# A change to a kernel

A Trainium2 kernel in Tile. Each change is traced through the code before it is run; then its result is given, and at the end why.

## The inputs

From the reference program:

~~~python
D_MODEL = 1024
BATCH = 1
SEQ = 1024
DEPTH = 1
NSA_HEADS = 8
NSA_KV_GROUPS = 2
NSA_HEAD_DIM = 64
CMP_BLOCK = 32
CMP_STRIDE = 16
CMP_HIDDEN = 128
SEL_BLOCK = 64
SEL_TOPK = 8
WINDOW = 512
Q_BLOCK = 128
GLA_HEADS = 4
GLA_DK = 64
GLA_DV = 128
GLA_CHUNK = 64
GLA_LOWRANK = 16
GLA_TAU = 16.0
D_FF = 2816
EPS = 1e-6
NEG_INF = -1e30
FORCE = 1e9
NSA_Q_W = NSA_HEADS * NSA_HEAD_DIM
NSA_KV_W = NSA_KV_GROUPS * NSA_HEAD_DIM
GLA_K_W = GLA_HEADS * GLA_DK
GLA_V_W = GLA_HEADS * GLA_DV
D_MIX = NSA_Q_W + GLA_V_W
IN_SPLITS = (NSA_Q_W, NSA_KV_W, NSA_KV_W, NSA_KV_W, NSA_KV_W, NSA_KV_W, NSA_KV_W, NSA_HEADS * 3, GLA_K_W, GLA_K_W, GLA_V_W, GLA_V_W, GLA_LOWRANK)
D_IN_PROJ = sum(IN_SPLITS)
kernel_name = 'nsa_gla_macaron_hybrid'
_drawn_inputs = setup_inputs
def setup_inputs(seed: int = 0) -> dict:
    key = jax.random.key(seed)
    ks = jax.random.split(key, 24)
    f32 = jnp.float32
    def nrm(k, shape, scale):
        return jax.random.normal(k, shape, f32) * scale
    def gain(k, n):
        return 1.0 + 0.02 * jax.random.normal(k, (DEPTH, n), f32)
    L = DEPTH
    return {
        'x': nrm(ks[0], (BATCH, SEQ, D_MODEL), 1.0),
        'ffn1_norm': gain(ks[1], D_MODEL),
        'ffn1_w_gate': nrm(ks[2], (L, D_MODEL, D_FF), D_MODEL ** -0.5),
        'ffn1_w_up': nrm(ks[3], (L, D_MODEL, D_FF), D_MODEL ** -0.5),
        'ffn1_w_down': nrm(ks[4], (L, D_FF, D_MODEL), D_FF ** -0.5),
        'mix_norm': gain(ks[5], D_MODEL),
        'w_in': nrm(ks[6], (L, D_MODEL, D_IN_PROJ), D_MODEL ** -0.5),
        'nsa_pe_k': nrm(ks[7], (L, CMP_BLOCK, NSA_HEAD_DIM), 0.02),
        'nsa_w1_k': nrm(ks[8], (L, CMP_BLOCK * NSA_HEAD_DIM, CMP_HIDDEN), (CMP_BLOCK * NSA_HEAD_DIM) ** -0.5),
        'nsa_w2_k': nrm(ks[9], (L, CMP_HIDDEN, NSA_HEAD_DIM), CMP_HIDDEN ** -0.5),
        'nsa_pe_v': nrm(ks[10], (L, CMP_BLOCK, NSA_HEAD_DIM), 0.02),
        'nsa_w1_v': nrm(ks[11], (L, CMP_BLOCK * NSA_HEAD_DIM, CMP_HIDDEN), (CMP_BLOCK * NSA_HEAD_DIM) ** -0.5),
        'nsa_w2_v': nrm(ks[12], (L, CMP_HIDDEN, NSA_HEAD_DIM), CMP_HIDDEN ** -0.5),
        'gla_w_a2': nrm(ks[13], (L, GLA_LOWRANK, GLA_K_W), GLA_LOWRANK ** -0.5),
        'gla_b_a': nrm(ks[14], (L, GLA_K_W), 0.1),
        'gla_norm': gain(ks[15], GLA_DV),
        'w_out': nrm(ks[16], (L, D_MIX, D_MODEL), D_MIX ** -0.5),
        'ffn2_norm': gain(ks[17], D_MODEL),
        'ffn2_w_gate': nrm(ks[18], (L, D_MODEL, D_FF), D_MODEL ** -0.5),
        'ffn2_w_up': nrm(ks[19], (L, D_MODEL, D_FF), D_MODEL ** -0.5),
        'ffn2_w_down': nrm(ks[20], (L, D_FF, D_MODEL), D_FF ** -0.5),
        'final_norm': 1.0 + 0.02 * jax.random.normal(ks[21], (D_MODEL,), f32),
    }
def setup_inputs(seed=0):
    import zlib
    import numpy as np
    out = dict(_drawn_inputs(seed))
    spreads = {}
    factors = {'ffn1_norm': 5.148,
     'mix_norm': 3.223,
     'nsa_pe_k': 200.0,
     'nsa_pe_v': 200.0,
     'gla_b_a': 3.404,
     'gla_norm': 21.069,
     'ffn2_norm': 29.276,
     'final_norm': 20.714}
    for name, (base, spread) in spreads.items():
        noise = np.random.default_rng([zlib.crc32(name.encode()), seed]).standard_normal(out[name].shape)
        drawn = base * np.exp(spread * noise) if base else spread * noise
        out[name] = __import__('jax').numpy.asarray(drawn.astype(out[name].dtype))
    for name, factor in factors.items():
        out[name] = (out[name] * factor).astype(out[name].dtype)
    return out
~~~

## The kernel

This version passes the check below. Parts that the changes do not touch are left out, as marked.

~~~python
from contextlib import ExitStack
import concourse.bass as bass
import concourse.tile as tile
from concourse import mybir
F32 = mybir.dt.float32
R32 = mybir.dt.float32r
BF = mybir.dt.bfloat16
I32 = mybir.dt.int32
AF = mybir.ActivationFunctionType
OP = mybir.AluOpType
AX = mybir.AxisListType
PSUM = bass.MemoryType.PSUM
D = 1024
T = 1024
# ... lines 15 to 21 left out
SCR = (3, 0)
# ... lines 23 to 25 left out
PRE, APART, DELAY, QUAD, LA, LB, LC, LD, SD, SE, AHEAD, QM, PA, PB, Y1, Y2, TB, CD, CE, CF, YY, WF, NY = 2, 8, 8, 2, 1, 2, 2, 3, 0, 2, 3, 0, 6, 6, 3, 1, 3, 0, 0, 0, 8, 5, 0
# ... lines 27 to 30 left out
class Layer:
    def __init__(self, ctx, tc, ins, out, dbg):
# ... lines 33 to 42 left out
        self.nt = pool("nt", 2)
# ... lines 44 to 52 left out
    def tick(self, n=1):
        for _ in range(n):
# ... lines 55 to 59 left out
            elif self.side:
                self.turn = True
                try:
                    next(self.side[0])
                except StopIteration:
                    self.side.pop(0)
# ... lines 66 to 70 left out
    def weight(self, i):
# ... lines 72 to 74 left out
        if any(w is self.wtile[i] for w, _ in self.wrest):
# ... lines 76 to 87 left out
    def open_slots(self, n, kind, side="left"):
        stack = ExitStack()
        new = []
        for i in range(n):
            pool = stack.enter_context(self.tc.tile_pool(name=f"{kind}{len(self.stacks)}_{i}", bufs=1, side=side))
# ... lines 93 to 95 left out
    def close_slots(self):
        stack, old = self.stacks.pop()
# ... lines 98 to 102 left out
    def take(self, kinds, name, dt=R32, shape=(128, 2, 512)):
# ... lines 104 to 110 left out
        raise ValueError(f"no slot for {name}")
    def free(self, *tiles):
        for t in tiles:
            self.vacant.append(self.home.pop(id(t))[1])
    def home_of(self, t):
        return self.home.get(id(t))
    def pairs(self, j):
        if self.ring[j] is None:
            self.ring[j] = []
            for _ in range(2):
                s = next(s for s in self.vacant if s[1] == self.ringkind)
# ... lines 122 to 140 left out
    def split(self, hi, lo, src):
        self.nc.scalar.activation(hi, src, AF.Copy)
        self.nc.vector.tensor_tensor(lo, src, hi.bitcast(F32), OP.subtract)
# ... lines 144 to 156 left out
    def fetch(self, n=1):
        for _ in range(n):
# ... lines 159 to 167 left out
            for j in range(2):
                self.nc.scalar.activation(w[j][:, 0], self.wraw[i][:, j * 512:j * 512 + 512], AF.Copy)
# ... lines 170 to 177 left out
    def squares(self, st, x, ts, k, eng, first="acc"):
        nc = self.nc
        n = st["n"] = st.get("n", 0) + 1
        if n == 1 and "acc" in st:
            sq = st["acc"]
        elif n == 1 and first == "acc":
            sq = self.nt.tile([128, 512], F32, name="acc", bufs=1)
        else:
            sq = self.nt.tile([128, 512], F32, name=first if n == 1 else "sq")
        sq = sq[:, :ts.stop - ts.start]
        nc.scalar.activation(sq, x[:, k, ts], AF.Square)
        st.setdefault("sums", []).append(sq)
        if len(st["sums"]) > 2:
            acc, prev, _ = st["sums"]
            eng.tensor_tensor(acc, acc, prev, OP.add)
            del st["sums"][1]
    def total(self, st, eng):
        acc, last = st["sums"]
        eng.tensor_tensor(acc, acc, last, OP.add)
        st["sums"] = [acc]
    def rms(self, st, bank=3):
        nc = self.nc
        sums = st["sums"]
        nt = sums[0].shape[1] // 128
        ss = (self.one_bank(bank) if isinstance(bank, int) else bank[0])[:, :nt]
        for i, sq in enumerate(sums):
            for tt in range(nt):
                nc.tensor.matmul(ss[:, tt:tt + 1], sq[:, tt * 128:tt * 128 + 128], self.ones, start=(i == 0 and tt == 0),
                                 stop=(i == len(sums) - 1 and tt == nt - 1), skip_group_check=True)
        yield
        v = self.small.tile([128, 4], F32, name="v")[:, :nt]
        nc.vector.tensor_scalar(v, ss, 1.0 / D, EPS, op0=OP.mult, op1=OP.add)
        r = self.small.tile([128, 4], F32, name="r")
        nc.gpsimd.tensor_tensor(r[:, :nt], v, self.mhalf[:, :nt], OP.pow)
        yield
        yield
        st["rb"] = (self.one_bank(bank) if isinstance(bank, int) else bank[1])[:, :nt * 128]
        for tt in range(nt):
            nc.tensor.matmul(st["rb"][:, tt * 128:tt * 128 + 128], r[:, tt:tt + 1].to_broadcast([128, 128]),
                             self.ident, start=(tt == 0), stop=(tt == nt - 1), skip_group_check=True)
        yield
    def norm(self, st, x, h, which, half, bank=3, inplace=False, wait=0, pace=1):
# ... lines 220 to 222 left out
        for _ in range(1 + wait):
# ... lines 224 to 226 left out
    def normed(self, rb, x, h, which, half, inplace=False, pace=1):
# ... lines 228 to 230 left out
        for k in range(KT + 2):
            if k > 1:
                lows.pop(0)()
            if k < KT:
                hf = x[:, k, ts] if inplace else self.nt.tile([128, 512], F32, name="hf")
                nc.vector.scalar_tensor_tensor(hf, x[:, k, ts], self.gains[:, which, k:k + 1], rb,
                                               op0=OP.mult, op1=OP.mult)
                lows.append(self.halve(h[half][k], hf))
            for _ in range(int((k + 1) * pace) - int(k * pace)):
                yield
    def halve(self, t, src):
        self.nc.scalar.activation(t[:, 0], src, AF.Copy)
        return lambda: self.nc.vector.tensor_tensor(t[:, 1], src, t[:, 0].bitcast(F32), OP.subtract)
    def lift(self, x, h, which, half, k):
# ... lines 245 to 247 left out
        nc.scalar.activation(hi, xk, AF.Copy, scale=gain)
        nc.vector.scalar_tensor_tensor(h[half][k][:, 1], xk, gain, hi.bitcast(F32), op0=OP.mult, op1=OP.subtract)
    def combine(self, x, B, std, pace=1):
        nc = self.nc
        lo, hi = slice(0, 512), slice(512, T)
# ... lines 253 to 259 left out
        for k in range(4):
            minus(x[:, k, lo], x[:, k, hi], x[:, k, lo])
# ... lines 262 to 264 left out
            minus(x[:, k + 4, hi], x[:, k + 4, hi], x[:, k, lo])
            yield from step()
        lows = []
        for name, k0, ts in (("T2", 4, hi), ("T3", 0, hi), ("T1", 0, lo), ("T4", 4, lo)):
            while self.room("TA") < (5 if self.pos[0] >= 8 * std - 2 else 9):
                self.reserve = 4 * (self.pos[0] >= 8 * std)
                if lows:
                    lows.pop(0)()
                yield
            self.reserve = 0
            t = [self.take("TA", name) for _ in range(4)]
            for k in range(4):
                if name == "T4":
                    minus(x[:, 4 + k, lo], x[:, 4 + k, lo], x[:, 4 + k, hi])
                    yield from step()
                if len(lows) == 2:
                    lows.pop(0)()
# ... lines 282 to 284 left out
        while lows:
            lows.pop(0)()
            yield from step()
    def ffn(self, w, B, rb, std, late, load, raws, hooks):
        nc = self.nc
        S, V, G, W, X, Y, Z, Q, L = [], {}, [], {}, {}, {}, {}, {}, {}
# ... lines 291 to 295 left out
        def stock():
            if not S:
                S.extend(self.take("TA", "S", F32) for _ in range(2))
            return S
        def sums(f, what):
            g, u = raws[f]
            a11, a12, a21, a22 = g[:, :512], g[:, 512:], u[:, :512], u[:, 512:]
            if what:
                V[f] = [self.take("RTA", "v", F32) for _ in range(2)]
            (s1, s2), (s3, s4) = [[t[:, i] for i in range(2)] for t in V[f]]
            for o, p, q, op in ((s1, a21, a22, OP.add), (s2, s1, a11, OP.subtract), (s3, a11, a21, OP.subtract)) \
# ... lines 307 to 313 left out
        def ready(f, q, kinds):
# ... lines 315 to 320 left out
            nc.scalar.activation(t[:, 0], a, AF.Copy)
            def low():
# ... lines 323 to 325 left out
                if q == "A22":
                    self.free(raws.pop(f)[1])
# ... lines 328 to 334 left out
        def product(f, q, b, bank, first, last, post=None, keep=False):
            def mm():
                for _ in range(999):
# ... lines 338 to 346 left out
                if not keep:
                    self.free(W.pop((f, q)))
            seq.append(((f, q), lambda kinds: ready(f, q, kinds), mm, post))
        def extra():
            if not G:
                G.extend(self.take("TA", "g", F32) for _ in range(2))
# ... lines 353 to 357 left out
        def sums2(f, t0, t1):
            if f < HK:
                if f >= std:
                    send(bd[1][f], t0)
                t = self.nt.tile([128, 512], F32, name="sq")
# ... lines 363 to 366 left out
            k, l = f - HK, L.pop(f)
            t = self.nt.tile([128, 512], F32, name="sq")
# ... lines 369 to 378 left out
        def plain(f, half):
            def gate():
                z, u = Q.pop((f, half))
                scale = None if half else rb()
                t0 = L[f][:, 0] if half else extra()[1][:, f % 2]
                t = self.nt.tile([128, 512], F32, name="acc", bufs=1) if half else t0
                if scale is not None:
                    z, u, p = *[self.nt.tile([128, 512], F32, name=n) for n in ("hf", "sq")], (z, u)
# ... lines 387 to 390 left out
                nc.vector.scalar_tensor_tensor(t, t, 1.0, z, op0=OP.add, op1=OP.mult)
                nc.vector.tensor_tensor(t, t, u, OP.mult)
                if half:
                    sums2(f, t0, t)
                    self.free(L.pop(f))
# ... lines 396 to 405 left out
            for m in range(2):
                for i in range(2):
                    product(f, f"A{m + 1}{i + 1}", f"{kind}{i + 1}{half + 1}", lambda m=m: bank(m), i == 0, i == 1,
                            (lambda: todo.append([late if half == 0 else 1, gate])) if m and i else None, half == 0)
        def snap(dst, src):
            nc.scalar.activation(dst, src, AF.Copy)
        def strassen(f):
# ... lines 413 to 421 left out
            def p1():
                st["a"] = self.nt.tile([128, 512], F32, name="hf")
                snap(st["a"], X[f])
            def p2():
                a = st["a"]
                t = st["t"] = extra()[1][:, f % 2]
                nc.vector.tensor_tensor(a, Z.pop(f), a, OP.add)
                nc.scalar.activation(t, a, AF.Tanh, scale=0.5)
                todo.append([0, lambda: nc.vector.scalar_tensor_tensor(t, t, 1.0, a, op0=OP.add, op1=OP.mult)])
            def p6():
                snap(extra()[0][:, 0], X[f])
            def p5():
                snap(G[0][:, 1], X[f])
                todo.append([0, lambda: nc.vector.tensor_tensor(G[0][:, 1], Y[f], G[0][:, 1], OP.add)])
            def p3():
                z = X.pop(f)
                t = st["t1"] = self.nt.tile([128, 512], F32, name="acc", bufs=1)
                nc.scalar.activation(t, z, AF.Tanh, scale=0.5)
                def more():
                    nc.vector.scalar_tensor_tensor(t, t, 1.0, z, op0=OP.add, op1=OP.mult)
                    nc.vector.tensor_tensor(t, t, G[0][:, 1], OP.mult)
                todo.append([0, more])
            def p4():
                t = st["t"]
                nc.vector.tensor_tensor(G[0][:, 0], Y.pop(f), G[0][:, 0], OP.add)
# ... lines 447 to 473 left out
        def stream(room, n=99):
            while loads and n and self.room("TA") > room and (len(have) < AHEAD2 or not room):
                key, srcs = loads.pop(0)
# ... lines 477 to 484 left out
        def used(key):
            uses[key] -= 1
            if not uses[key]:
                self.free(have.pop(key))
        a2, b2, s2 = {}, {}, {}
        def hi_lo(src, kinds, name):
            t = self.take(kinds, name)
            nc.scalar.activation(t[:, 0], src, AF.Copy)
            return t, lambda: minus(t[:, 1], src, t[:, 0].bitcast(F32))
        def ready2(q, k, kinds):
# ... lines 495 to 512 left out
            if q == 5:
                m = need(("M", k))
                nc.vector.tensor_tensor(s, m[:, 0], m[:, 1], OP.add)
# ... lines 516 to 533 left out
        def second(q, k):
# ... lines 535 to 546 left out
            def done(ks):
                for k in ks:
                    self.free(a2.pop((q, k)), b2.pop((q, k)))
            def store(j, cs=slice(0, 512)):
                ot, tc = og * 4 + j, slice(ts.start + cs.start, ts.start + cs.stop)
                nc.vector.scalar_tensor_tensor(x_[0][:, ot, tc], banks[one][j][:, cs], 0.25, x_[0][:, ot, tc],
                                               op0=OP.mult, op1=OP.add)
# ... lines 554 to 609 left out
        def step(i=None):
            n = at_[0]
            key, make = seq[n][:2]
            if make and key not in made:
# ... lines 614 to 620 left out
                made.add(key)
# ... lines 622 to 629 left out
        def go():
            for i, (key, _, mm, post) in enumerate(seq):
# ... lines 632 to 642 left out
                if key[0] == FT - 1 and key[1] in gone:
                    self.free(*B.pop(gone[key[1]]))
# ... lines 645 to 679 left out
    def gates_and_decays(self, gsT, gT, gates, la, wa, w3):
        nc = self.nc
        nc.scalar.activation(w3, wa, AF.Copy)
# ... lines 683 to 687 left out
        nc.vector.tensor_scalar(gates, gates, 0.5, 0.5, op0=OP.mult, op1=OP.add)
# ... lines 689 to 710 left out
    def gla(self, h, qk, la, gv, wr, og_dram, one, work):
# ... lines 712 to 760 left out
        def scores2(i, A, kp):
# ... lines 762 to 764 left out
            nc.scalar.activation(kt, kp, AF.Copy)
# ... lines 766 to 773 left out
        def inter(i, c, o, eb, kv):
# ... lines 775 to 780 left out
            if i < 7 or c == 0:
                for pr in range(2):
                    nc.vector.scalar_tensor_tensor(S[1 - c][:, pr], S[c][:, pr],
                                                   eb[:, pr, c * 64 + 63:c * 64 + 64], kv[:, c, pr],
                                                   op0=OP.mult, op1=OP.add)
        def finish(i, o, sg):
            og = self.nt.tile([128, 512], F32, name="acc", bufs=1).rearrange("p (h t) -> p h t", h=4)
# ... lines 788 to 790 left out
            nc.vector.tensor_reduce(ss, og, AX.X, OP.add)
            nc.vector.tensor_scalar(ss, ss, 4.0 / 128, 4.0 * EPS, op0=OP.mult, op1=OP.add)
            nc.gpsimd.tensor_tensor(ss, ss, self.mhalf, OP.pow)
            og = self.nt.tile([128, 512], F32, name="sq").rearrange("p (h t) -> p h t", h=4)
# ... lines 795 to 825 left out
        for i in range(8):
# ... lines 827 to 853 left out
            nc.vector.scalar_tensor_tensor(sg, sg, 1.0, p4, op0=OP.add, op1=OP.mult)
# ... lines 855 to 864 left out
    def compress(self, X, Kc, Vc, one):
# ... lines 866 to 868 left out
        W = []
# ... lines 870 to 875 left out
        def product(b):
            w1, _, pe = W[b]
# ... lines 878 to 882 left out
        for b, (w1, w2, pe) in enumerate(W):
# ... lines 884 to 886 left out
            nc.vector.tensor_reduce(pb, m.rearrange("p j h -> p h j"), AX.X, OP.add)
# ... lines 888 to 897 left out
            nc.vector.tensor_scalar(z, z, p[:, 128:129], None, op0=OP.add)
            u = one.tile([128, 126], F32, name="u")
            nc.vector.tensor_tensor(u, z, z, OP.mult)
            nc.vector.tensor_scalar(u, u, 0.044715, 1.0, op0=OP.mult, op1=OP.add)
# ... lines 902 to 904 left out
            nc.vector.scalar_tensor_tensor(u, u, 1.0, z, op0=OP.add, op1=OP.mult)
# ... lines 906 to 908 left out
            if b == 0:
                nc.tensor.matmul(p2[:64, :126], w2, u, start=True, stop=True)
                for g in range(2):
                    nc.scalar.activation(Kc[g * 64:g * 64 + 64, g, :63], p2[:64, g * 63:g * 63 + 63], AF.Copy,
                                         scale=0.5)
            else:
# ... lines 915 to 917 left out
                nc.scalar.activation(c[:63], p2[:63, :128], AF.Copy, scale=0.5)
                for g in range(2):
                    cg = c[:63, g * 64:g * 64 + 64]
                    hi = one.tile([64, 64], R32, name="hi")
                    nc.scalar.activation(hi[:63], cg, AF.Copy)
# ... lines 923 to 925 left out
    def queries(self, w, q0, h, Qfd, Q1d, K2, masks, st, early, start):
# ... lines 927 to 934 left out
        for r, half in [(0, 0), (0, 1)] + [(r, half) for half in HF for r in (1, 2, 3)]:
            p = self.fm(w + r, 128, h, half, 2 if half == HF[0] else 1) if r else q0[half]
            q = early() if (r, half ^ HF[0]) in EQ else st.tile([128, 4, 2, 128], R32, name="q")
            qf = self.nt.tile([128, 512], F32, name="hf")
            nc.scalar.activation(qf, p, AF.Copy, scale=0.125)
# ... lines 940 to 944 left out
            nc.sync.dma_start(Q1d[bs, :, :, r].rearrange("b s p t -> p (b s) t"),
                              q.bitcast(F32).rearrange("p b s t -> p (b s) t"))
            if 0 < r < 3 and half == HF[1]:
                self.later(1)
    def keys(self, w, h, K1, K2, V):
        nc = self.nc
        for b in range(2):
            for half in range(2):
                ts = slice(half * 512, half * 512 + 512)
                p = self.fm(w + 4 + b, 128, h, half, 1)
                for g in range(2):
                    pg = p[g * 64:g * 64 + 64]
                    nc.scalar.activation(K1[b, g][:64, ts], pg, AF.Copy)
                    hi = K1[b, g][:64, ts].bitcast(F32)
                    nc.scalar.activation(K1[b, g][64:, ts], hi, AF.Copy)
                    nc.vector.tensor_tensor(K2[b, g][:64, ts], pg, hi, OP.subtract)
            self.later(1)
        def multiply(p, j, i, ks=range(KT)):
            self.tm(p[:, i], w + 6, 256, h, 2 * j + i, ks, first=(i == 0), last=(i == 1))
        def store(p, j):
            for i in range(2):
                nc.scalar.activation(V[:, 2 * j + i, :, :64], p[:, i], AF.Copy)
                nc.vector.tensor_tensor(V[:, 2 * j + i, :, 64:], p[:, i],
                                        V[:, 2 * j + i, :, :64].bitcast(F32), OP.subtract)
        for j in range(4):
            p = self.bank().rearrange("p (i v d) -> p i v d", i=2, v=4)
            multiply(p, j, 0)
            multiply(p, j, 1, range(KT if j < 3 else 4))
            if j < 3:
                store(p, j)
        return lambda: multiply(p, 3, 1, range(4, 8)), lambda: store(p, 3)
    def compressed(self, b, Q, masks, scr, small, bank, out, pcd, seld):
        nc = self.nc
        cm, idb, cs = masks
        many = lambda t: t[:, :, None].to_broadcast([128, 8, 64])
        word = lambda i, n: small[:, i:i + n]
        p = scr[:, :512].rearrange("p (h n) -> p h n", h=8)
        nm, den, gc = word(0, 8), word(8, 8), word(16, 8)
        s = bank().rearrange("p (h n) -> p h n", h=8)
        nc.tensor.matmul(s, self.ident_r, Q[:, 1].bitcast(R32), start=True, stop=False,
                         skip_group_check=True)
        for r in range(4):
            nc.tensor.matmul(s[:, 2 * r:2 * r + 2], Q[:, 0, r * 128:r * 128 + 128], self.Kc, start=False, stop=(r == 3),
                             skip_group_check=True)
            if r % 2:
                yield
        nc.gpsimd.tensor_copy(gc.rearrange("p (r g) -> p r g", g=2),
                              self.gates[:, b, :24].rearrange("p (g r c) -> p r g c", g=2, r=4)[:, :, :, 0])
        yield "read"
        nc.vector.tensor_reduce(nm, s, AX.X, OP.max)
        nc.vector.tensor_tensor(p, s, many(nm), OP.subtract)
        yield
        yield
        nc.scalar.activation(p, p, AF.Exp)
        yield
        yield
        nc.vector.tensor_reduce(den, p, AX.X, OP.add)
        nc.vector.reciprocal(den, den)
        if b == 0:
            nc.vector.tensor_scalar(den, den, cs[:, 128:129], None, op0=OP.mult)
        if b < 4:
            nc.vector.tensor_tensor(den, den, gc, OP.mult)
        yield
        (nc.vector if b < 4 else nc.gpsimd).tensor_tensor(p, p, many(den), OP.mult)
        yield
        yield
        if b >= 4:
            t = scr[:, 512:768].rearrange("p (r g n) -> p r g n", r=2, g=2)
            pr = p.rearrange("p (r g) n -> p r g n", g=2)
            nc.gpsimd.tensor_tensor(t, pr[:, :2], pr[:, 2:], OP.add)
            ip = scr[:, 768:896].rearrange("p (g s f) -> p g s f", g=2, f=4)
            nc.gpsimd.tensor_tensor(ip.rearrange("p g s f -> p g (s f)"), t[:, 0], t[:, 1], OP.add)
            nc.gpsimd.tensor_tensor(p, p, many(gc), OP.mult)
            yield
            yield
            keep = cs[:, 0:64].rearrange("p (b s) -> p b s", b=4)
            add = cs[:, 64:128].rearrange("p (b s) -> p b s", b=4)
            im = word(32, 32).rearrange("p (g s) -> p g s", g=2)
            nc.vector.tensor_reduce(im, ip, AX.X, OP.add)
            nc.vector.tensor_tensor(im[:, :, 1:], im[:, :, 1:], ip[:, :, :15, 3], OP.add)
# ... lines 1025 to 1031 stand in the diff
            nc.tensor.transpose(pT[:, r * 128:r * 128 + 128],
                                p[:, 2 * r:2 * r + 2].rearrange("p g n -> p (g n)"), self.ident)
        if b >= 4:
            tri = cm[:, 256:512].rearrange("p (j i) -> p j i", i=16)[:, None].to_broadcast([128, 2, 16, 16])
            rk = word(64, 32).rearrange("p (g s) -> p g s", g=2)
            c1, c2 = [scr[:, o:o + 256].bitcast(BF).rearrange("p (g j i) -> p g j i", g=2, j=16) for o in (512, 768)]
            vi = im[:, :, None, :].to_broadcast([128, 2, 16, 16])
            vj = im[:, :, :, None].to_broadcast([128, 2, 16, 16])
            nc.vector.tensor_tensor(c1, vi, vj, OP.is_equal)
            nc.vector.tensor_tensor(c2, vi, vj, OP.is_gt)
            yield
            nc.vector.tensor_tensor(c1, c1, tri, OP.mult)
            nc.vector.tensor_tensor(c1, c1, c2, OP.add)
            yield
            nc.vector.tensor_reduce(rk, c1, AX.X, OP.add)
            sel = word(96, 32)
            nc.vector.tensor_scalar(sel.rearrange("p (s g) -> p g s", g=2), rk, 7.5, NEG, op0=OP.is_ge, op1=OP.mult)
        yield
        pt = out()
        f = scr[:, :512]
        nc.scalar.activation(f, pT, AF.Copy)
        yield
        nc.scalar.activation(pt[:, 0], f, AF.Copy)
        yield
        nc.gpsimd.tensor_tensor(pt[:, 1], f, pt[:, 0].bitcast(F32), OP.subtract)
        if b >= 4:
            for _ in range(Y1):
                yield
            sT = bank()[:32, :128]
            nc.tensor.transpose(sT, sel, self.ident)
            yield
            sv = scr[:32, 512:640]
            nc.scalar.activation(sv.bitcast(R32), sT, AF.Copy)
            nc.scalar.dma_start(seld[b - 4].rearrange("s g t -> (s g) t"), sv)
        yield
        yield
        nc.gpsimd.dma_start(pcd[b], pt.bitcast(F32))
    def braid(self, chains, apart, delay):
        chains, live, wait = list(chains), {}, 0
        for _ in range(delay):
            yield
        while chains or live:
            wait -= 1
            if chains and wait <= 0 and chains[0][0] not in live:
                slot, c = chains.pop(0)
                live[slot] = c
                wait = apart
            for slot in list(live):
                try:
                    next(live[slot])
                except StopIteration:
                    del live[slot]
            yield
    def products(self, b, br, rs, g, Q, K1, K2, masks):
        nc = self.nc
        idb, md, mw = masks[1], masks[0][:, :128], masks[0][:, 128:256]
        lo = max(0, b - 4) if br else 0
        n = (b + 1 - lo) * 128
        nr = len(rs)
        nch = 2 if n > 512 else 1
        w = n // nch
        s = self.pair()
        if nr == 4:
            s = s.rearrange("p c (i w) -> p (c i) w", i=2)
        per = 2 if nr == 4 else 1
        for i, r in enumerate(rs):
            for c in range(nch):
                k0 = lo * 128 + c * w
                for j, kk in enumerate((K1, K2)):
                    nc.tensor.matmul(s[:, i + c, :w], Q[:, j, r], kk[br, g][:, k0:k0 + w],
                                     start=(j == 0 and i % per == 0), stop=False, skip_group_check=True)
            spots = [(n - 128, md)]
            if br and b >= 4:
                spots.append((0, mw))
            for m0, m in spots:
                c = i + m0 // w
                o0 = m0 % w
                nc.tensor.matmul(s[:, c, o0:o0 + 128], idb, m, start=False, stop=(i % per == per - 1),
                                 skip_group_check=True)
        return lo, n, nch, s[:, :nr * nch, :w]
    def attention(self, queries, Q, pcd, K1, K2, V, og_dram, h0, masks, first, store):
        nc, tc, ins, gates, Vc = self.nc, self.tc, self.ins, self.gates, self.Vc
        with ExitStack() as ctx:
            pp = ctx.enter_context(tc.tile_pool(name="pp", bufs=PB))
            tp = ctx.enter_context(tc.tile_pool(name="tp", bufs=5))
            one = ctx.enter_context(tc.tile_pool(name="one", bufs=1))
            sp = ctx.enter_context(tc.tile_pool(name="sp", bufs=2))
            cnt = [0, 0]
            pp.tile([128, 640], F32, name="p", tag="p1")
            def soft(b, br, rs, g, Q):
                lo, n, nch, sv = first.pop(0) if first else self.products(b, br, rs, g, Q, K1, K2, masks)
                nr = len(rs)
                if nr * n > 640 or not br or b == 0:
                    p = pp.tile([128, 1024], F32, name="p", tag="p0", bufs=PA)
                else:
                    p = pp.tile([128, 640], F32, name="p", tag="p1")
                p = p[:, :nr * n].rearrange("p (r n) -> p r n", r=nr)
                den = sp.tile([128, 4], F32, name="den1", bufs=4)
                nm = sp.tile([128, 4], F32, name="nm1", bufs=4)
                def top():
                    if nr == 1:
                        nc.vector.tensor_reduce(nm[:, :1], sv, AX.XY, OP.max, negate=True)
                    else:
                        nc.vector.tensor_reduce(nm[:, :nr], sv, AX.X, OP.max, negate=True)
                def exp():
                    for i in range(nr):
                        nc.scalar.activation(p[:, i].rearrange("p (c w) -> p c w", c=nch), sv[:, i * nch:i * nch + nch],
                                             AF.Exp, bias=nm[:, i:i + 1], accum_out=den[:, i:i + 1])
                def scale():
                    rd = sp.tile([128, 4], F32, name="rd", bufs=4)
                    nc.vector.reciprocal(rd[:, :nr], den[:, :nr])
                    for i, r in enumerate(rs):
                        hd = g * 4 + r
                        gt = gates[:, b, hd * 3 + 1 + br:hd * 3 + 2 + br]
                        eng = nc.vector if b < SD or b < SE and i == 0 else nc.gpsimd
# ... lines 1147 to 1153 stand in the diff
                        return
                    late.pop(0)[1]()
            def tiles(b, br, g, P, st):
                lo, nk = P[0]["lo"], P[0]["nk"]
                heads = [p for u in P for p in u["p"]]
                def step(k):
                    cnt[0] += 1
                    t = self.one_bank((0, 1, 3)[cnt[0] % TB])
                    for r in range(4):
                        nc.tensor.transpose(t[:, r * 128:r * 128 + 128], heads[r][:, k * 128:k * 128 + 128],
                                            self.ident)
                    yield
                    pt = tp.tile([128, 2, 512], R32, name="pt", tag="pt")
                    if b < CF and k == 0:
                        nc.vector.tensor_copy(pt[:, 0], t)
                    else:
                        nc.scalar.activation(pt[:, 0], t, AF.Copy)
                    yield
                    nc.vector.tensor_tensor(pt[:, 1], t, pt[:, 0].bitcast(F32), OP.subtract)
                    def product():
                        if br and k == 0:
                            st["o", g] = self.one_bank(2)
                            mm(st["o", g], Vc[:, g], st["pc"][:, g], start=True, stop=False, skip_group_check=True)
                        o, v = st["o", g], V[:, lo + k, 2 * br + g]
                        last = not br and k == nk - 1
                        mm(o, v, pt[:, 0], start=False, stop=False, skip_group_check=True)
                        mm(o, v, pt[:, 1], start=False, stop=last, skip_group_check=True)
# ... lines 1181 to 1200 stand in the diff
                    nc.vector.tensor_copy(hi.bitcast(R32), lo)
                else:
                    nc.scalar.activation(hi.bitcast(R32), lo, AF.Copy)
                yield
                nc.gpsimd.tensor_tensor(lo.bitcast(R32), lo, hi, OP.subtract)
                half, ts = b // 4, slice(b % 4 * 128, b % 4 * 128 + 128)
                eng = nc.gpsimd if (b, g) == ORDER[-1] else nc.sync
                for s, t in enumerate((hi, lo)):
                    eng.dma_start(og_dram[half][g * 64:g * 64 + 64, s, 0:4, ts],
                                  t.rearrange("p (r t) -> p r t", r=4))
                stored[0] += half == 0
            ends, res = [], {}
            units = [(b, g, br, rs) for b, g in ORDER for br in (1, 0)
                     for rs in (((0, 1, 2, 3),) if b < QUAD else ((0, 1), (2, 3)) if b < 4 else ((0,), (1,), (2,), (3,)))]
            def step_ends():
                for _ in range(2 * len(ends) - 1):
                    if ends and next(ends[0][0], ends) is ends:
                        ends.pop(0)
            def first_half():
                if stored[0] == 8:
                    stored[0] = 0
                    for k in range(KT):
                        nc.sync.dma_start(h0[k].bitcast(F32), og_dram[0][:, :, k])
            def scores(n):
                if n >= len(units):
                    return None
                b, g, br, rs = units[n]
                if rs[0] == 0 and br:
                    i = ORDER.index((b, g)) + AHEAD
                    if i < 16:
                        Q[ORDER[i]] = queries(*ORDER[i])
                if rs[0] == 0 and br and b not in res:
                    pc = tp.tile([128, 2, 512], R32, name="pct", tag="pct", bufs=3)
                    for i in range(4):
                        nc.sync.dma_start(pc[i % 2 * 64:i % 2 * 64 + 64, i // 2].bitcast(F32),
                                          pcd[b, i // 2 * 64:i // 2 * 64 + 64, i % 2])
                    res[b] = {"pc": pc}
                return soft(b, br, rs, g, Q[b, g])
            work, done, prev, P = [], [], None, {}
            nxt = scores(0)
            for n, (b, g, br, rs) in enumerate(units):
                cur, slot[0] = nxt, n
                for d in done:
                    d[0] += 1
                if done and done[0][0] > (LA if b < QUAD else LB if b < 4 else LC if b == 4 else LD):
                    work += done.pop(0)[1]
                    quota, owed = max(len(work) * len(rs) / 4, QM), 0.5
                take = []
                if work:
                    owed += quota
                    take = [work.pop(0) for _ in range(min(int(owed), len(work)))]
                    owed -= len(take)
                cur["top"]()
                if prev:
                    prev["scale"]()
                for t in 2 * take[:2]:
                    next(t)
                cur["exp"]()
                if n == 1:
                    store()
                for t in take[:2]:
                    next(t)
                nxt = scores(n + 1)
                flush(2)
                for t in take[2:]:
                    for _ in range(3):
                        next(t)
                flush(2)
                prev = cur
                step_ends()
                P.setdefault((b, g, br), []).append(cur)
                if rs[-1] == 3:
                    done.append([0, tiles(b, br, g, P[b, g, br], res[b])])
                if (b, g, br, rs[0]) == (*ORDER[-2], 1, 0):
                    self.weights(self.wproj)
                    self.owed = 0
                    self.raws(0)
                if n == len(units) - WF:
                    self.fetch()
                elif n > len(units) - WF:
# ... lines 1281 to 1290 stand in the diff
                if len(work) - i < 5:
                    step_ends()
                first_half()
            flush()
        return step_ends, ends
    def mixer(self, x, h, w, free_x, new_x):
        nc, tc, ins = self.nc, self.tc, self.ins
        xs = self.xs
        Qfd = self.dram.tile([8, 128, 4, 128], F32, name="Qfd")
        Q1d = self.dram.tile([8, 2, 128, 4, 128], F32, name="Q1d")
        og = [self.dram.tile([128, 2, KT, 512], F32, name=f"og{i}") for i in range(2)]
        c0 = ExitStack()
        with ExitStack() as c2:
            gp = c2.enter_context(tc.tile_pool(name="gp", bufs=1))
            la = gp.tile([128, 8, 256], F32, name="la")
            qk = gp.tile([128, 4, T], F32, name="qk")
            with ExitStack() as c1:
                one = c1.enter_context(tc.tile_pool(name="one", bufs=1))
                gsT = one.tile([96, T], R32, name="gsT")
                gT = one.tile([32, T], F32, name="gT")
                unit = one.tile([64, 1], F32, name="unit")
                nc.gpsimd.dma_start(unit, ins["c_unit"])
                X = [one.tile([128, 2, 8, 64], F32, name=f"X{b}") for b in range(2)]
                def ev(i, half, p):
                    ts = slice(half * 512, half * 512 + 512)
                    if i == 0:
                        for o in (0, 64):
                            nc.scalar.activation(gsT[o:o + 32, ts], p[:32], AF.Identity, bias=unit[:32])
                        nc.scalar.activation(gT[:, ts], p[32:64], AF.Copy)
                        nc.vector.scalar_tensor_tensor(gsT[32:64, ts], p[:32], unit[:32], gsT[:32, ts].bitcast(F32),
                                                       op0=OP.add, op1=OP.subtract)
                    elif i > 2:
                        nc.scalar.activation(qk[:, i - 3, ts], p, AF.Copy, scale=0.125 if i < 5 else 1.0)
                    else:
                        p2 = p.rearrange("p (n j e) -> p n j e", j=8, e=2)
                        for g in range(2):
                            for e in range(2):
                                f = nc.vector.tensor_copy if e else nc.scalar.copy
                                f(X[i - 1][e * 64:e * 64 + 64, g, :, half * 32:half * 32 + 32]
                                  .rearrange("p j n -> p n j"), p2[g * 64:g * 64 + 64, :, :, e])
                for half in range(2):
                    if half:
                        self.drain()
                    for i in range(3 if half else 6):
                        ev(i, half, self.fm(w + i, 64 if i == 0 else 128, h, half))
                        if half:
                            self.later(1)
                free_x()
                mc = c0.enter_context(tc.tile_pool(name="mc", bufs=1, side="right"))
                gates = self.gates = mc.tile([128, 8, 32], F32, name="gates")
                Kc = self.Kc = mc.tile([128, 2, 64], F32, name="Kc")
                Vc = self.Vc = mc.tile([128, 2, 128], R32, name="Vc")
                cp = c1.enter_context(tc.tile_pool(name="cp", bufs=2))
                wa = cp.tile([96, 256], F32, name="wa", bufs=1)
                for o in (0, 32, 64):
                    nc.gpsimd.dma_start(wa[o:o + 32], ins["w_a2"])
                w3 = cp.tile([96, 256], R32, name="w3", bufs=1)
                comp = self.compress(X, Kc, Vc, cp)
                next(comp)
                next(comp)
                self.side.append(self.braid([(0, self.gates_and_decays(gsT, gT, gates, la, wa, w3)), (1, comp)], 4, 0))
                for i, half in ((3, 1), (4, 1), (5, 1), (6, 0), (6, 1)):
                    ev(i, half, self.fm(w + i, 128, h, half))
                    if half:
                        self.later(1)
                self.drain()
            gq = c2.enter_context(tc.tile_pool(name="gq", bufs=1))
            work = c2.enter_context(tc.tile_pool(name="work", bufs=2))
            gv = gq.tile([128, 8, 512], F32, name="gv")
            gla = self.gla(h, qk, la, gv, w + 11, og, gq, work)
            next(gla)
            for i in range(8):
                p = self.one_bank(i % 2)
                self.tm(p, w + 7, 512, h, i)
                nc.scalar.activation(gv[:, i], p, AF.Copy)
            self.later(4)
            self.drain()
            next(gla)
            q0 = []
            self.nbank = 2
            for half in range(2):
                q0.append(self.fm(w + 15, 128, h, half))
            for _ in gla:
                pass
        with ExitStack() as c3:
# ... lines 1376 to 1379 left out
            V = vp.tile([128, 8, 4, 128], R32, name="V")
# ... lines 1381 to 1414 left out
            def start(half):
# ... lines 1416 to 1420 left out
                else:
                    while due:
                        load(due.pop(0))
            def chain(n, slot):
                b = EARLY[n]
                while n not in Qf or slot > 1 and HF[1] not in there:
                    yield
                if not room:
                    words = self.nt.tile([128, 512], F32, name="acc", bufs=1)
                    pairs = [self.pair() for _ in range(2)]
                    room.extend([words, [pairs[0][:, 0], pairs[1][:, 0], self.one_bank(3), pairs[0][:, 1]], {}])
                if slot not in room[2]:
                    room[2][slot] = self.ring[SCR[slot // 2]][slot % 2][0].tile([128, 1024], F32, name="scr", tag="s")
                words, banks, scr = room
                c = self.compressed(
                    b, Qf[n], masks, scr[slot], words[:, slot * 128:slot * 128 + 128], lambda: banks[slot],
# ... lines 1437 to 1446 left out
            with tc.tile_pool(name="st", bufs=1, side="right") as st:
# ... lines 1448 to 1464 left out
            h = [[self.take("T", "h") for _ in range(KT)]]
            step_ends, ends = self.attention(queries, Q, pcd, K1, K2, V, og, h[0], masks, first, store)
# ... lines 1467 to 1469 left out
        h.append([self.take("A", "h") for _ in range(KT)])
# ... lines 1471 to 1476 left out
        while ends:
# ... lines 1478 to 1487 left out
    def run(self, ffn=True):
# ... lines 1489 to 1501 left out
        h = [[self.take("AT", "h") for _ in range(KT)] for _ in range(2)]
# ... lines 1503 to 1544 left out
        def first(std):
# ... lines 1546 to 1552 left out
            for half, t0 in enumerate((0, 24)):
                yield from until(t0)
                if half:
                    for _ in range(2):
                        next(rms[0])
                for k in range(KT):
                    if half and t0 + k == 28:
                        for _ in range(2):
                            next(rms[0])
                    self.squares(ns[half], x, slice(half * 512, half * 512 + 512), k, nc.vector, "hf" if half else "acc")
                    yield from until(t0 + k + 1)
                    if half and t0 + k == 30:
                        nc.scalar.activation(rb[:, 0], ns[0]["rb"], AF.Copy)
                self.total(ns[half], nc.vector)
            yield from until(36)
            for _ in range(2):
                next(rms[1])
            yield from until(40)
            for _ in range(2):
                next(rms[1])
# ... lines 1573 to 1582 left out
            for k in range(KT + 2):
                if k > 1:
                    lows.pop(0)()
# ... lines 1586 to 1597 left out
        def post(ts, ot):
# ... lines 1599 to 1601 left out
            if "acc" not in ns2[half]:
                ns2[half]["acc"] = self.nt.tile([128, 512], F32, name="acc", bufs=1) if half else acc[0][:, 0]
# ... lines 1604 to 1611 left out
        def mixed(half):
            hm[half] = [self.take("A", "h") for _ in range(KT)]
# ... lines 1614 to 1627 left out
        step, settle, go = self.ffn(w1, B, lambda: rms_of[0][:, 0], std, 5, loader(w1), raws,
                                    {"post": post, "x": again(ins["xT"]), (10, "A22"): self.round_consts,
                                     ("2", 3, 2): lambda: self.raws(0), ("3", 0): lambda: self.later(2),
                                     (std, "A11"): lambda: self.free(*B.pop("12"), rms_of[0])})
# ... lines 1632 to 1643 left out
        raws.clear()
# ... lines 1645 to 1655 left out
        def finish(st, ts, bank, wait):
            x = xb[0]
            for _ in range(wait):
# ... lines 1659 to 1681 left out
        step, settle, go = self.ffn(w2, B, lambda: None, std, 1, loader(w2), raws,
                            {"post": post2, "x": again(xs), "parts": (slice(0, 256), slice(256, 512)), (std, "A11"): lambda: self.free(*B.pop("12"))})
        for half in range(2):
            ts = slice(half * 512, half * 512 + 512)
            for i in range(2 * half, KT + 2 * half):
                ot = i % KT
                p = self.fm(i, 128, h, half)
                nc.vector.tensor_tensor(x[:, ot, ts], x[:, ot, ts], p, OP.add)
# ... lines 1690 to 1701 left out
            hg[half] = [self.take("AT" if half else "TA", "h") for _ in range(KT)]
# ... lines 1703 to 1729 left out
    at = dict(q=0, kc=512, vc=640, ks=768, vs=896, kw=1024, vw=1152, gn=1280, gq=1304, gk=1560, gv=1816,
              gr=2328, ga=2840)
# ... lines 1732 to 1736 left out
    tiles = [feat(np.concatenate([col("ga", 0, 16), zero(16), col("gn", 0, 24), zero(72)], 1))]
# ... lines 1738 to 1755 left out
def constants():
# ... lines 1757 to 1764 left out
    same = (i[:, None] <= i[None]) & (i[:, None] // 64 == i[None] // 64)
# ... lines 1766 to 1792 left out
    add = np.where(ok, np.where(forced, f(1e9), f(0)), f(-1e9)).reshape(128, 64)
    valid = (i >= 31).astype(f)[:, None]
    c["c_sel"] = np.concatenate([keep, add, valid], 1)
# ... lines 1796 to 1812 left out
~~~

## The check

Each version is built for the chip and then run in the instruction-level simulator with its race detector on. The run must end, and the outputs must be finite and agree with the reference within bounds. A version can fail by a data race, a semaphore race, a deadlock, NaN or inf, wrong values, a read of memory that it has not written, or a refusal by the build. The simulator fills memory that was never written with NaN and refuses most reads of bytes that still belong to an earlier tile. Tile gives a tile its slot at its first write; tiles of one tag take their slots in the order in which the code first writes them, while other ready work may be reordered; a deadlock over slots is found when the kernel is built.

## Change 1, to the kernel above

~~~diff
--- before.py
+++ after.py
@@ -1025,7 +1025,7 @@
             nc.vector.tensor_tensor(im, im, keep[:, b - 4, None, :].to_broadcast([128, 2, 16]), OP.mult)
             nc.vector.tensor_tensor(im, im, add[:, b - 4, None, :].to_broadcast([128, 2, 16]), OP.add)
             yield
-        for _ in range(Y2 + (b >= 4)):
+        for _ in range(Y2 + (b >= 4 or b == 0)):
             yield
         pT = bank()
         for r in range(4):
@@ -1147,7 +1147,7 @@
                         eng.tensor_scalar(p[:, i], p[:, i], rd[:, i:i + 1], gt, op0=OP.mult, op1=OP.mult)
                 return dict(p=[p[:, i] for i in range(nr)], lo=lo, nk=n // 128, top=top, exp=exp, scale=scale)
             mm = nc.tensor.matmul
-            late, slot, stored = [], [0], [0]
+            late, slot, stored, fresh = [], [0], [0], []
             def flush(keep=0):
                 while len(late) > keep:
                     if keep and late[0][0] and ends and ends[-1][1] == slot[0]:
@@ -1181,20 +1181,15 @@
                         if last:
                             ends.append((collect(b, g, o), slot[0]))
                             next(ends[-1][0])
+                            fresh[:] = [ends[-1][0]]
                     late.append((br and k == 0, product))
                     yield
                 return [step(k) for k in range(nk)]
             def collect(b, g, o):
-                f = self.nt.tile([128, 512], F32, name="sq")
-                if b < CD:
-                    nc.vector.tensor_copy(f, o)
-                else:
-                    nc.scalar.activation(f, o, AF.Copy)
+                lo = self.nt.tile([128, 512], F32, name="hf")[:64]
+                nc.scalar.activation(lo, o[64:], AF.Copy)
                 yield
-                lo = self.nt.tile([128, 512], F32, name="hf")[:64]
-                nc.scalar.activation(lo, f[64:], AF.Copy)
-                yield
-                nc.gpsimd.tensor_tensor(lo, f[:64], lo, OP.add)
+                nc.vector.tensor_tensor(lo, o[:64], lo, OP.add)
                 yield
                 hi = self.nt.tile([128, 512], F32, name="hf")[:64]
                 if b < CE:
@@ -1281,10 +1276,13 @@
                     self.settle()
                 first_half()
             prev["scale"]()
+            fresh.clear()
             for _, d in done:
                 work += d
             for i, t in enumerate(work):
                 slot[0] += 1
+                if fresh:
+                    next(fresh.pop())
                 for _ in t:
                     pass
                 flush(2)
~~~

### Trace

**Step 1. The diff in order.**
- `compressed`: `range(Y2 + (b >= 4 or b == 0))` adds one yield for b = 0 before `pT = bank()`.
- `attention`: a new list `fresh`; when a group's last product creates a `collect`, `fresh[:]` holds that generator.
- `collect`: tile `f` (`nt`, name "sq") disappears. `lo` (`nt`, name "hf") is now written by ScalarE straight from `o[64:]`, which is PSUM bank 2, in the first step. After a yield VectorE writes `lo` from `o[:64]` and `lo`. The `hi` tile ("hf") and the subtraction follow. One step fewer.
- Tail: `fresh.clear()`, then `next(fresh.pop())` at the start of an iteration.

**Step 2. The b = 0 yield.** Does the extra yield separate a producer from a consumer? It only postpones the transposes of `p`, whose last writer is the multiplication by `many(den)`. Tracked dependencies still order them, and the generator stays in its own slot. `banks[slot]` is that slot's alone in the printed `chain`. Nothing fails here from what is printed.

**Step 3. Operands of the new `collect`.** ScalarE reads PSUM partitions 64 to 127 and writes SBUF partitions 0 to 63. The printed `ev` has the same shift out of PSUM into X. The VectorE instruction has one PSUM tensor input (`o[:64]`) and one SBUF input, both F32; "PSUM — Partial Sum Buffer" allows at most one tensor input from PSUM for VectorE, so this is within the rule. It was on GpSimd with SBUF operands before; GpSimd cannot read PSUM, and the engine was changed to suit. ScalarE and VectorE read different quadrants of bank 2, and the second waits on `lo` from the first anyway. The sum is the same two halves, so the values stay as they were.

**Step 4. Is bank 2 reopened before the VectorE read is written?** The steps of one collect are now: S1 the ScalarE copy (at creation), S2 the VectorE add, S3 `hi`, S4 the subtraction and DMAs, ending the generator. The opening product is held back in the creating slot by `ends[-1][1] == slot[0]`, and `step_ends()` comes after both `flush(2)` calls. It makes `2 * len(ends) - 1` steps. Each older collect has had S2 and so has at most 2 left, and the newest needs 1: with L collects at most 2(L-1) + 1 = 2L - 1 steps. The count suffices, so in the main loop S2 is written before the next slot's opening.

**Step 5. The tail.** `step_ends` runs there only for the last items, which is why `next(fresh.pop())` exists. Taking a last group with b = 7: its window entry gives one step in the last unit, four are left, and eight join them, making 12. At i = 0 the last product of the preceding group can run and create a collect. At i = 1 `fresh` supplies S2 before `flush(2)` opens bank 2. From i = 8 `step_ends` supplies S3, then S4. Could `next(fresh.pop())` meet an exhausted generator? Creation precedes it by one iteration, and here no `step_ends` comes between, so it does not raise. The final collect returns with only S1 done; the lines of `mixer` before `while ends:` are left out, so whether bank 2 is taken there cannot be seen.

**Step 6. The slots of "hf".** The pool is `self.nt = pool("nt", 2)`, and "hf" tiles are asked for without `bufs`, so the tag appears to have two slots. In the passing code a collect took only "sq" at creation; its `lo` and `hi` were taken when it stood first in `ends`, so the order was always E0.lo, E0.hi, E1.lo, E1.hi. Now `lo` is taken at creation. Question: can E1 be created before E0 has reached S3?

**Step 7. The first slots by hand.** ORDER is left out; the trace takes the groups with b < 2 as consecutive, (0,0), (0,1), (1,0), (1,1). QUAD = 2, so each has two units with nr = 4, and LA = 1.
- An entry appended in slot n has age 2 in slot n+2 and is popped there. `quota` = len(work), so all its steps are taken at once.
- Slot 2: late = [open0]. Slot 3: [open0, close0].
- Slot 4: the first step of (0,1) is appended, length 3, `flush(2)` runs open0.
- Slot 5: late = [close0, open1, close1]; close0 runs and creates E0, and S1 takes E0.lo. The length is then 2. `step_ends` with length 1 does S2 of E0.
- Slot 6: the entry of (1,0), window, has nk = (1 + 1)·128 / 128 = 2, `owed` = 2.5, two steps. late = [open1, close1, a, b], length 4. The guard compares 5 with 6 and does not hold, so open1 runs, then close1. This creates E1, and S1 takes E1.lo. Only afterwards does `step_ends` (3 steps) write S3 of E0, which takes E0.hi, then S4 of E0 and S2 of E1.

The order of first writes on "hf" is E0.lo, E1.lo, E0.hi, E1.hi.

**Step 8. Who frees a slot for E0.hi?** Two slots are held by E0.lo and E1.lo.
- E0.lo is last used by `tensor_tensor(lo.bitcast(R32), lo, hi, OP.subtract)` and its DMA. The subtraction reads E0.hi, which is not yet written.
- E1.lo is last used by the same lines of E1, which read E1.hi. That tile comes after E0.hi in the tag's order, so it cannot be written first.

Reordering other ready work cannot help, because both releases depend on the very tile that waits. The cycle closes: E0.hi waits for a slot, and every slot waits for E0.hi. The engine used for `hi` (copy on VectorE or ScalarE) does not matter.

**Step 9. Does the old code have this cycle?** It took E1.f on "sq" in slot 6, with E0.f in the other "sq" slot and already readable. E0.lo and E0.hi then had both "hf" slots, so nothing was blocked. The removed "sq" tile was thus what decoupled the creation from "hf".

**Step 10. Later groups.** For b = 2 and 3 a group spans 4 units and for b ≥ 4 it spans 8, so E0 normally reaches S3 one slot after its creation, before another collect. The close spacing belongs to the one-step groups of b = 0. In the traced tail E_prev ends before the last collect starts.

**Step 11. Weighing.** Bank 2 in the main loop closes with the 2L - 1 count, the operands are legal and the values are unchanged. The unseen return path into `mixer` is only a possibility. The "hf" order in slots 5 and 6 is a cycle over slots that holds on every schedule, given the consecutive small groups and two slots of that tag, and the build would find it first. The forecast is a deadlock.

Verdict before the run: it deadlocks (chance of passing: 17 in 100).

### Result

The version deadlocked.

~~~text
DeadlockException: Deadlock detected!
Tile hf_8495 (needed by I-8496, InstActivation from kernel.py::1198) is waiting for a slot of tag 'hf' (without tag= or offset=, a tile's tag is its name) of pool 'nt' (bufs=2); all of that tag's slots are held by hf_8441, hf_8493.
Tile pair_8565 (needed by I-8566, InstMatmult from kernel.py::1101) is waiting for a slot of tag 's' of pool 'pp2' (bufs=2); all of that tag's slots are held by pair_8471, pair_8538.
If the tiles on a line above must be live at the same time, raise bufs= for their tag or give some of them another tag.
  line 1806, in kernel: with tile.TileContext(nc) as tc:
~~~

## Trying a fix

Steps 7 and 8 found this cycle: `hf_8495`, written by the `hi` activation at 1198, is the older collect's `hi`; `hf_8441` and `hf_8493` are the two `lo` tiles. The second line, `pair_8565` from 1101, is likely a consequence. The first `lo` needs another tag.

~~~diff
--- before.py
+++ after.py
@@ -1187,5 +1187,5 @@
                 return [step(k) for k in range(nk)]
             def collect(b, g, o):
-                lo = self.nt.tile([128, 512], F32, name="hf")[:64]
+                lo = self.nt.tile([128, 512], F32, name="sq")[:64]
                 nc.scalar.activation(lo, o[64:], AF.Copy)
                 yield
@@ -1291,4 +1291,6 @@
                 first_half()
             flush()
+            if fresh:
+                next(fresh.pop())
         return step_ends, ends
     def mixer(self, x, h, w, free_x, new_x):
~~~

With `lo` on "sq", only `hi` takes "hf", and the older collect ends before a third is created, so two slots serve each tag without new space. The second edit writes the last VectorE read of bank 2 before the return, the gap that step 5 left open. Risks are that `lo` holds "sq" until its DMA, perhaps into left-out `mixer` lines, and that the `pair_8565` line has a cause of its own. Chance of passing: 80 in 100.

The patched version passed the check.

With both hunks in, neither waiting line came back. The cycle over "hf" lies in slots 5 and 6, before the second hunk can act, so the tag move is what removes it. The patched version was not run on a chip. It cures the fault and keeps the change. The forecast's "only `hi` takes "hf"" holds for `collect` alone: `qf` in `queries` has `name="hf"` too. It gives up an "sq" slot until `lo`'s DMA. The hunk before `return`, resting partly on left-out `mixer` lines, was not tested alone and is not proven needed.

## Why change 1 failed

The rule comes from the section on the check: the slots of a tag go out in the order in which the code first writes its tiles. The passing kernel took only `f` ("sq") at creation, and `lo` and `hi` when the collect stood at the head of `ends`, so no later collect could take an "hf" slot ahead of an earlier `hi`.

On a chip. The build stops while the instructions are being ordered, so no program exists and nothing reaches a chip.

On a chip. The build stops while the instructions are being ordered, so no program exists and nothing reaches a chip.

The trace in hindsight. The forecast was right, and by the right cause. Steps 7 and 8 decided it. Recounted: `2 * len(ends) - 1` gives 1 step in slot 5 and 3 in slot 6, and slot 6 takes two products because nk = 2.

Steps 6 and 7 rested on unprinted facts. The message settles two slots for the tag, and its adjacent ids fit the assumed ORDER. The doubt in step 5 about bank 2 after the return into `mixer` is not settled by the patched version, which writes that read before the return.

To carry over. When a change moves a tile's first write to an earlier stage of interleaved generators, write out the first writes of that tag across two live generators. Check that no later generator takes the last slot before the earlier one has the tile that releases its own.
